# A change to a kernel

A Trainium2 kernel in Tile. Each change is traced through the code before it is run; then its result is given, and at the end why.

## The inputs

From the reference program:

~~~python
D_MODEL = 1024
BATCH = 1
SEQ = 256
DEPTH = 2
HEAD_DIM = 64
D_ATTN = 512
N_ATTN_HEADS = D_ATTN // HEAD_DIM
D_SGU = 512
N_SGU_GROUPS = 4
SGU_GROUP_DIM = D_SGU // N_SGU_GROUPS
CHUNK = 128
D_MIX = D_ATTN + D_SGU
D_IN = 3 * D_ATTN + 2 * D_SGU
D_FF = 2816
DILATED_PATTERNS = ((128, 1), (512, 4), (2048, 16))
ROPE_THETA = 500000.0
ROPE_DIM = HEAD_DIM // 4
EPS = 1e-6
NEG_INF = -1e30
kernel_name = "hybrid_dilated_attn_sgu_macaron"
_first_inputs = setup_inputs
_narrow_inputs = setup_inputs
~~~

The reference program's inputs, by name, type and shape:

~~~text
x: float32 [1, 256, 1024]
norm_ffn1: float32 [2, 1024]
ffn1_w_gate: float32 [2, 1024, 2816]
ffn1_w_up: float32 [2, 1024, 2816]
ffn1_w_down: float32 [2, 2816, 1024]
norm_mix: float32 [2, 1024]
w_in: float32 [2, 1024, 2560]
sgu_ln_g: float32 [2, 512]
sgu_ln_b: float32 [2, 512]
sgu_w: float32 [2, 4, 128, 128]
sgu_b: float32 [2, 4, 128]
out_norm_attn: float32 [2, 512]
out_norm_sgu: float32 [2, 512]
w_out: float32 [2, 1024, 1024]
norm_ffn2: float32 [2, 1024]
ffn2_w_gate: float32 [2, 1024, 2816]
ffn2_w_up: float32 [2, 1024, 2816]
ffn2_w_down: float32 [2, 2816, 1024]
final_norm: float32 [1024]
~~~

## The kernel

This version passes the check below.

~~~python
import math
from contextlib import ExitStack
import numpy as np
import concourse.bass as bass
import concourse.tile as tile
from concourse import mybir
from concourse._compat import with_exitstack
F32 = mybir.dt.float32
F32R = mybir.dt.float32r
AF = mybir.ActivationFunctionType
ALU = mybir.AluOpType
PSUM = bass.MemoryType.PSUM
P = 128
D = 1024
S = 256
NT = S // P
DEPTH = 2
H = 8
DH = 64
DA = 512
DG = 512
NG = 4
FF = 2816
KD = D // P
KF = FF // P
W = 512
NCH = FF // W
REM = FF - NCH * W
ROPE = 16
THETA = 500000.0
EPS = 1e-6
PATTERNS = ((128, 1), (512, 4), (2048, 16))
MASKED = -1e30
NCOL = 36
RAW_BUFS = 3
SPLIT_BUFS = 3
AHEAD = 2
def weight_units():
    units = []
    for l in range(DEPTH):
        for f in ("ffn1", "mix", "ffn2"):
            if f == "mix":
                for c in ((0, 1), (4,), (3,), (2,)):
                    for kk in (0, 1):
                        for cc in c:
                            units.append((l, "w_in", range(4 * kk, 4 * kk + 4), cc))
                for rows in (range(4, 8), range(4)):
                    for d in (0, 1):
                        units.append((l, "w_out", rows, d))
                continue
            for c in range(NCH):
                order = ((0, 0), (1, 0), (0, 1), (1, 1)) if c == 0 else ((0, 0), (0, 1), (1, 0), (1, 1))
                for m, kk in order:
                    units.append((l, f + ("_w_gate", "_w_up")[m], range(4 * kk, 4 * kk + 4), c))
            for kk in (0, 1):
                units.append((l, f + "_rem", range(4 * kk, 4 * kk + 4), 0))
            for d in (0, 1):
                for k0 in range(0, KF, 4):
                    units.append((l, f + "_w_down", range(k0, min(k0 + 4, KF)), d))
    return units
UNITS = weight_units()
@with_exitstack
def trunk_kernel(ctx: ExitStack, tc: tile.TileContext, ws, x, xt, cols, rows, sgw, ident, bias, rot, out):
    nc = tc.nc
    const = ctx.enter_context(tc.tile_pool(name="const", bufs=1))
    wp = ctx.enter_context(tc.tile_pool(name="wp", bufs=SPLIT_BUFS))
    big = ctx.enter_context(tc.tile_pool(name="big", bufs=1))
    act = ctx.enter_context(tc.tile_pool(name="act", bufs=4))
    small = ctx.enter_context(tc.tile_pool(name="small", bufs=4))
    ps_acc = ctx.enter_context(tc.tile_pool(name="ps_acc", bufs=4, space=PSUM))
    ps_tp = ctx.enter_context(tc.tile_pool(name="ps_tp", bufs=2, space=PSUM))
    ps_sc = ctx.enter_context(tc.tile_pool(name="ps_sc", bufs=2, space=PSUM))
    def f32(ap):
        return ap.bitcast(F32)
    offsets = np.concatenate([[0], np.cumsum([P * len(u[2]) * W for u in UNITS])])
    raws, splits = {}, {}
    def load_unit(i):
        n = len(UNITS[i][2])
        t = wp.tile([P, 4 * W], F32, tag="raw", name="raw", bufs=RAW_BUFS)
        src = ws[int(offsets[i]):int(offsets[i + 1])].rearrange("(p f) -> p f", p=P)
        step = W if i == 0 else n * W
        for c in range(0, n * W, step):
            for load in extra.pop((i, c // W), ()):
                load()
            nc.sync.dma_start(t[:, c:c + step], src[:, c:c + step])
        raws[i] = t
    def split_unit(i, before=None):
        n = len(UNITS[i][2])
        raw = raws.pop(i)
        hi = wp.tile([P, 4 * W], F32R, tag="whi", name="whi")
        lo = wp.tile([P, 4 * W], F32R, tag="wlo", name="wlo")
        step = W if i == 0 else 2 * W
        for c in range(0, n * W, step):
            s = slice(c, c + step)
            if before:
                before(c // W)
            nc.scalar.activation(hi[:, s], raw[:, s], AF.Copy)
            nc.vector.tensor_tensor(lo[:, s], raw[:, s], f32(hi[:, s]), op=ALU.subtract)
        splits[i] = hi, lo
    done = {"load": 0, "split": 0, "used": 0}
    def run_ahead(i):
        while done["load"] < min(len(UNITS), i + AHEAD + RAW_BUFS):
            load_unit(done["load"])
            done["load"] += 1
            while done["split"] < min(done["load"], i + AHEAD):
                split_unit(done["split"])
                done["split"] += 1
        while done["split"] < min(done["load"], i + AHEAD):
            split_unit(done["split"])
            done["split"] += 1
    def multiply(acc, lhs, start, stop):
        i = done["used"]
        done["used"] += 1
        run_ahead(i + 1)
        hi, lo = splits.pop(i)
        ks = UNITS[i][2]
        for j, k in enumerate(ks):
            xh, xl = lhs(k)
            wh, wl = hi[:, j * W:(j + 1) * W], lo[:, j * W:(j + 1) * W]
            for t in range(NT):
                s = slice(t * P, (t + 1) * P)
                nc.tensor.matmul(acc[t], xh[:, s], wh, start=start and j == 0, stop=False)
                nc.tensor.matmul(acc[t], xh[:, s], wl, start=False, stop=False)
                nc.tensor.matmul(acc[t], xl[:, s], wh, start=False, stop=stop and j == len(ks) - 1)
    def accumulators(name):
        return [ps_acc.tile([P, W], F32, tag="acc", name=f"{name}{t}") for t in range(NT)]
    xT = {}
    def new_xT():
        return tuple(big.tile([P, KD, S], F32R, tag=f"xT{n}", name=f"xT{n}") for n in "hl")
    cols_sb = const.tile([P, DEPTH * NCOL], F32, name="cols_sb")
    xt_sb = big.tile([P, KD * S], F32, tag="h0", name="xt_sb")
    x_sb = const.tile([P, NT, D], F32, name="x_sb")
    id_sb = const.tile([P, P], F32, name="id_sb")
    rot_sb = const.tile([P, NT, 2, ROPE], F32, name="rot_sb")
    bias_sb = const.tile([P, NT, S], F32, name="bias_sb")
    sgw_sb = const.tile([P, DEPTH, NG, P], F32, name="sgw_sb")
    ln_sb = const.tile([P, DEPTH, 2, DG], F32, name="ln_sb")
    fin_sb = const.tile([P, D], F32, name="fin_sb")
    n_ln = DEPTH * 2 * DG
    def fetch(dst, src):
        return lambda: nc.sync.dma_start(dst, src)
    def fetch_xt(k, n):
        return fetch(xt_sb[:, k * S:(k + n) * S], xt[:, k * S:(k + n) * S])
    extra = {
        (0, 0): [fetch(cols_sb, cols), fetch_xt(0, 1)],
        (0, 1): [fetch_xt(1, 1)],
        (0, 2): [fetch_xt(2, 2)],
        (2, 0): [fetch_xt(4, 4)],
        (3, 0): [fetch(x_sb, x)],
        (4, 0): [fetch(id_sb, ident)],
        (8, 0): [fetch(rot_sb, rot), fetch(bias_sb, bias)],
        (10, 0): [fetch(sgw_sb, sgw)],
        (12, 0): [fetch(ln_sb.rearrange("p a b c -> p (a b c)"), rows[None, :n_ln].to_broadcast([P, n_ln]))],
        (14, 0): [fetch(fin_sb, rows[None, n_ln:].to_broadcast([P, D]))],
    }
    half = const.tile([P, 1], F32, name="half")
    nc.gpsimd.memset(half, -0.5)
    def col(l, c):
        return cols_sb[:, l * NCOL + c:l * NCOL + c + 1]
    def square_sum(dst, src):
        junk = act.tile([P, W], F32, tag="junk", name="junk", bufs=2)
        nc.scalar.activation(junk, src, AF.Square, accum_out=dst)
    def inverse_root(ssq, n, pre=None):
        v = small.tile([P, 3, NT], F32, tag="root", name="root")
        if ssq.shape[2] == 2:
            nc.gpsimd.tensor_tensor(v[:, 0], ssq[:, :, 0], ssq[:, :, 1], op=ALU.add)
            src = v[:, 0]
        else:
            src = ssq[:, :, 0]
        nc.gpsimd.tensor_scalar(v[:, 1], src, 1.0 / n, EPS, op0=ALU.mult, op1=ALU.add)
        nc.gpsimd.tensor_tensor(v[:, 2], v[:, 1], half.to_broadcast([P, NT]), op=ALU.pow)
        return v[:, 2]
    def turn_blocks(dst, src, c):
        to = dst.rearrange("p k (t b j) -> p t k b j", t=NT, b=4)
        frm = src.rearrange("p t (k c i) -> p t k c i", c=4, i=32)
        for b in range(4):
            nc.vector.transpose(to[32 * c:32 * c + 32, :, :, b, :], frm[32 * b:32 * b + 32, :, :, c, :])
    def split_turned(dst_hi, dst_lo, src):
        nc.scalar.activation(dst_hi, src, AF.Copy)
        nc.vector.tensor_tensor(dst_lo, src, f32(dst_hi), op=ALU.subtract)
    def transpose_split(dst_hi, dst_lo, srcs, gain=None):
        for j0 in range(0, len(srcs), 2):
            pt = ps_tp.tile([P, 2, S], F32, tag="tp", name="pt")
            for j in range(2):
                for t in range(NT):
                    nc.tensor.transpose(pt[:, j, t * P:(t + 1) * P], srcs[j0 + j][t], id_sb)
            if gain is None:
                nc.scalar.activation(dst_hi[:, j0:j0 + 2, :], pt, AF.Copy)
                nc.vector.tensor_tensor(dst_lo[:, j0:j0 + 2, :], pt, f32(dst_hi[:, j0:j0 + 2, :]), op=ALU.subtract)
                continue
            for j in range(2):
                g = gain(j0 + j)
                nc.scalar.activation(dst_hi[:, j0 + j, :], pt[:, j], AF.Copy, scale=g)
                nc.vector.scalar_tensor_tensor(dst_lo[:, j0 + j, :], pt[:, j], g, f32(dst_hi[:, j0 + j, :]),
                                               op0=ALU.mult, op1=ALU.subtract)
    class Stream:
        def __init__(self, l, first_col):
            self.l, self.c = l, first_col
            self.hi, self.lo = new_xT()
            self.ssq = small.tile([P, NT, 2], F32, tag="ssq", name="ssq")
        def squares(self, d):
            for t in range(NT):
                square_sum(self.ssq[:, t, d:d + 1], x_sb[:, t, d * W:(d + 1) * W])
        def turn(self, d):
            srcs = [[x_sb[:, t, k * P:(k + 1) * P] for t in range(NT)] for k in range(4 * d, 4 * d + 4)]
            transpose_split(self.hi[:, 4 * d:4 * d + 4], self.lo[:, 4 * d:4 * d + 4], srcs,
                            lambda j: col(self.l, self.c + 4 * d + j))
        def turn_early(self, part):
            if part == 0:
                self.turned = act.tile([P, 4, S], F32, tag="turned", name="turned", bufs=1)
            turn_blocks(self.turned, x_sb[:, :, :W], part)
            if part == 3:
                for k in range(4):
                    g = col(self.l, self.c + k)
                    nc.scalar.activation(self.hi[:, k], self.turned[:, k], AF.Copy, scale=g)
                    nc.vector.scalar_tensor_tensor(self.lo[:, k], self.turned[:, k], g, f32(self.hi[:, k]),
                                                   op0=ALU.mult, op1=ALU.subtract)
        def given(self, k):
            s = slice(k * S, (k + 1) * S)
            g = col(self.l, self.c + k)
            nc.scalar.activation(self.hi[:, k], xt_sb[:, s], AF.Copy, scale=g)
            nc.vector.scalar_tensor_tensor(self.lo[:, k], xt_sb[:, s], g, f32(self.hi[:, k]),
                                           op0=ALU.mult, op1=ALU.subtract)
        def lhs(self, k):
            return self.hi[:, k], self.lo[:, k]
    def first_stream():
        st = Stream(0, 0)
        nothing = small.tile([P, 1], F32, tag="nothing", name="nothing")
        nc.scalar.activation(nothing, half, AF.Silu)
        for i in range(RAW_BUFS):
            load_unit(i)
        split_unit(0, st.given)
        done["load"], done["split"] = RAW_BUFS, 1
        return st
    def ffn(st, nxt, turn_second):
        hT = [[None, None] for _ in range(3)]
        turned = {}
        def h_group(f):
            a = f // 8
            if hT[a][0] is None:
                hT[a] = [big.tile([P, 8, S], F32R, tag=f"h{2 * a + n}", name=f"hT{n}") for n in range(2)]
            return hT[a]
        def h_lhs(f):
            hi, lo = h_group(f)
            return hi[:, f % 8], lo[:, f % 8]
        def h_turn(f0, h, part):
            n = h.shape[2] // P
            if part == 0:
                turned[f0] = act.tile([P, 4, S], F32, tag="turned", name="turned", bufs=1)
            turn_blocks(turned[f0][:, :n], h, part)
            if part == 3:
                for j in range(0, n, 2):
                    hi, lo = h_group(f0 + j)
                    a = (f0 + j) % 8
                    split_turned(hi[:, a:a + 2], lo[:, a:a + 2], turned[f0][:, j:j + 2])
        def gated(gate, w):
            ss = []
            for t in range(NT):
                s = act.tile([P, W], F32, tag="s", name="s")
                nc.scalar.activation(s[:, :w], gate[t], AF.Silu, scale=r[:, t:t + 1])
                ss.append(s)
            return ss
        def product(ss, up, w):
            h = act.tile([P, NT, W], F32, tag="h", name="h", bufs=2)
            for t in range(NT):
                nc.vector.scalar_tensor_tensor(h[:, t, :w], up[t], r[:, t:t + 1], ss[t][:, :w],
                                               op0=ALU.mult, op1=ALU.mult)
            return h[:, :, :w]
        late = None
        for c in range(NCH):
            gate, up = accumulators("gate"), None
            if c == 0:
                multiply(gate, st.lhs, True, False)
                turn_second()
                up = accumulators("up")
                multiply(up, st.lhs, True, False)
                r = inverse_root(st.ssq, D)
                multiply(gate, st.lhs, False, True)
                ss = gated(gate, W)
                multiply(up, st.lhs, False, True)
            else:
                multiply(gate, st.lhs, True, False)
                h_turn(*late, 0)
                multiply(gate, st.lhs, False, True)
                ss = gated(gate, W)
                h_turn(*late, 1)
                up = accumulators("up")
                multiply(up, st.lhs, True, False)
                h_turn(*late, 2)
                multiply(up, st.lhs, False, True)
                h_turn(*late, 3)
            late = (c * W // P, product(ss, up, W))
        both = accumulators("both")
        multiply(both, st.lhs, True, False)
        h_turn(*late, 0)
        h_turn(*late, 1)
        multiply(both, st.lhs, False, True)
        ss = gated([b[:, :REM] for b in both], REM)
        h_turn(*late, 2)
        h_turn(*late, 3)
        late = (NCH * W // P, product(ss, [b[:, REM:] for b in both], REM))
        new = None
        for d in (0, 1):
            acc = accumulators("down")
            for k0 in range(0, KF, 4):
                multiply(acc, h_lhs, k0 == 0, k0 + 4 >= KF)
                if d == 0 and k0 <= 12:
                    h_turn(*late, k0 // 4)
                if d == 1 and k0 <= 12 and new:
                    new.turn_early(k0 // 4)
            for t in range(NT):
                xs = x_sb[:, t, d * W:(d + 1) * W]
                nc.vector.scalar_tensor_tensor(xs, acc[t], 0.5, xs, op0=ALU.mult, op1=ALU.add)
            if d == 0:
                new = nxt()
            new.squares(d)
        return new
    def mixer(l, st, nxt):
        c0 = 8
        rr = None
        acc_q = accumulators("q")
        multiply(acc_q, st.lhs, True, False)
        st.turn(1)
        acc_k = accumulators("k")
        multiply(acc_k, st.lhs, True, False)
        r = inverse_root(st.ssq, D)
        r8 = small.tile([P, NT], F32, tag="r8", name="r8")
        nc.gpsimd.tensor_scalar(r8, r, 1.0 / math.sqrt(DH), 0.0, op0=ALU.mult, op1=ALU.add)
        multiply(acc_q, st.lhs, False, True)
        qk = big.tile([P, NT, 2, W], F32, tag="h0", name="qk")
        for t in range(NT):
            nc.scalar.activation(qk[:, t, 0], acc_q[t], AF.Copy, scale=r8[:, t:t + 1])
        multiply(acc_k, st.lhs, False, True)
        for t in range(NT):
            nc.scalar.activation(qk[:, t, 1], acc_k[t], AF.Copy, scale=r[:, t:t + 1])
        for t in range(NT):
            hv = qk[:, t].rearrange("p a (h e) -> p (a h) e", e=DH)
            ab = act.tile([P, 2, 2 * H, ROPE], F32, tag="ab", name="ab", bufs=2)
            cc = rot_sb[:, t, 0][:, None, :].to_broadcast([P, 2 * H, ROPE])
            sn = rot_sb[:, t, 1][:, None, :].to_broadcast([P, 2 * H, ROPE])
            e = ROPE // 2
            nc.vector.tensor_tensor(ab[:, 0], hv[:, :, :ROPE], cc, op=ALU.mult)
            nc.vector.tensor_tensor(ab[:, 1, :, :e], hv[:, :, e:ROPE], sn[:, :, :e], op=ALU.mult)
            nc.vector.tensor_tensor(ab[:, 1, :, e:], hv[:, :, :e], sn[:, :, e:], op=ALU.mult)
            nc.vector.tensor_tensor(hv[:, :, :ROPE], ab[:, 0], ab[:, 1], op=ALU.add)
        qkT = big.tile([P, 2 * NG, S], F32, tag="h1", name="qkT")
        pr = [big.tile([P, NT, 4, S], F32, tag=f"h{2 + a}", name="pr") for a in range(2)]
        prT = [big.tile([P, 4, 2, S], F32, tag=f"h{4 + a}", name="prT") for a in range(2)]
        mx = small.tile([P, NT, 2, H], F32, tag="mx", name="mx")
        sm = small.tile([P, NT, 2, H], F32, tag="sm", name="sm")
        def scores(a, t):
            bank = [ps_sc.tile([P, 2, S], F32, tag="sc", name="sc") for _ in range(2)]
            for p in range(2):
                for j in range(2):
                    s = slice(j * DH, (j + 1) * DH)
                    nc.tensor.matmul(bank[j][:, p], qkT[s, 2 * a + p, t * P:(t + 1) * P], qkT[s, NG + 2 * a + p, :],
                                     start=True, stop=True)
            for j in range(2):
                for p in range(2):
                    h = 2 * p + j
                    nc.vector.tensor_tensor_reduce(
                        out=pr[a][:, t, h], in0=bank[j][:, p], in1=bias_sb[:, t], scale=1.0, scalar=-3.0e38,
                        op0=ALU.add, op1=ALU.max, accum_out=mx[:, t, 0, 4 * a + h:4 * a + h + 1])
        def softmax(a, t):
            s = slice(4 * a, 4 * a + 4)
            nc.gpsimd.tensor_scalar(mx[:, t, 1, s], mx[:, t, 0, s], -1.0, 0.0, op0=ALU.mult, op1=ALU.add)
            for h in range(4):
                c = 4 * a + h
                nc.scalar.activation(pr[a][:, t, h], pr[a][:, t, h], AF.Exp, bias=mx[:, t, 1, c:c + 1],
                                     accum_out=sm[:, t, 0, c:c + 1])
        def turn_probs(a, part):
            turn_blocks(prT[a].rearrange("p h k s -> p (h k) s"), pr[a].rearrange("p t h s -> p t (h s)"), part)
        acc_g = accumulators("g")
        multiply(acc_g, st.lhs, True, False)
        for a in range(2):
            for j0 in (0, 2):
                pt = ps_tp.tile([P, 2, S], F32, tag="tp", name="pt")
                for j in range(2):
                    for t in range(NT):
                        nc.tensor.transpose(pt[:, j, t * P:(t + 1) * P],
                                            qk[:, t, a, (j0 + j) * P:(j0 + j + 1) * P], id_sb)
                nc.scalar.activation(qkT[:, 4 * a + j0:4 * a + j0 + 2, :], pt, AF.Copy)
        for t in range(NT):
            scores(0, t)
            softmax(0, t)
        multiply(acc_g, st.lhs, False, True)
        for t in range(NT):
            scores(1, t)
            softmax(1, t)
        acc = accumulators("u")
        multiply(acc, st.lhs, True, False)
        vn = [act.tile([P, W], F32, tag="s", name="vn") for _ in range(NT)]
        st6 = small.tile([P, NT, 6], F32, tag="st6", name="st6")
        mv = small.tile([P, NT, 2], F32, tag="mv", name="mv")
        for t in range(NT):
            nc.scalar.activation(vn[t], acc_g[t], AF.Gelu, scale=r[:, t:t + 1])
            nc.vector.bn_stats(st6[:, t], vn[t])
            nc.vector.bn_aggr(mv[:, t], st6[:, t])
        rs = small.tile([P, 2, NT], F32, tag="rs", name="rs")
        nc.gpsimd.tensor_scalar(rs[:, 0], mv[:, :, 1], 1.0, EPS, op0=ALU.mult, op1=ALU.add)
        nc.gpsimd.tensor_tensor(rs[:, 1], rs[:, 0], half.to_broadcast([P, NT]), op=ALU.pow)
        vv = big.tile([P, NT, W], F32, tag="vv", name="vv")
        for t in range(NT):
            nc.vector.tensor_scalar(vn[t], vn[t], mv[:, t, 0:1], rs[:, 1, t:t + 1], op0=ALU.subtract, op1=ALU.mult)
            nc.gpsimd.tensor_tensor(vn[t], vn[t], ln_sb[:, l, 0], op=ALU.mult)
            nc.gpsimd.tensor_tensor(vv[:, t], vn[t], ln_sb[:, l, 1], op=ALU.add)
        multiply(acc, st.lhs, False, True)
        uu = big.tile([P, NT, W], F32, tag="uu", name="uu")
        for t in range(NT):
            nc.scalar.activation(uu[:, t], acc[t], AF.Gelu, scale=r[:, t:t + 1])
        acc = accumulators("v")
        multiply(acc, st.lhs, True, False)
        sg = big.tile([P, NT, W], F32, tag="sg", name="sg")
        for g0 in (0, 2):
            bank = ps_sc.tile([P, 2, NT, P], F32, tag="sc", name="mixed")
            for g in range(2):
                s = slice((g0 + g) * P, (g0 + g + 1) * P)
                nc.tensor.matmul(bank[:, g], sgw_sb[:, l, g0 + g, :], vv[:, :, s], start=True, stop=True)
                nc.vector.scalar_tensor_tensor(sg[:, :, s], bank[:, g], col(l, 32 + g0 + g), uu[:, :, s],
                                               op0=ALU.add, op1=ALU.mult)
        ssq_s = small.tile([P, NT, 1], F32, tag="ssq_s", name="ssq_s")
        for t in range(NT):
            square_sum(ssq_s[:, t], sg[:, t])
        r_s = inverse_root(ssq_s, DG)
        multiply(acc, st.lhs, False, True)
        sgT = big.tile([P, 2, 4, S], F32R, tag="h0", name="sgT")
        transpose_split(sgT[:, 0], sgT[:, 1], [[sg[:, t, j * P:(j + 1) * P] for t in range(NT)] for j in range(4)],
                        lambda j: col(l, 28 + j))
        vs = act.tile([P, NT, W], F32, tag="h", name="v", bufs=2)
        for t in range(NT):
            nc.scalar.activation(vs[:, t], acc[t], AF.Copy, scale=r[:, t:t + 1])
        for a in range(2):
            for c in range(4):
                turn_probs(a, c)
        ssq_a = small.tile([P, NT, 1], F32, tag="ssq_a", name="ssq_a")
        def values():
            aa = []
            for t in range(NT):
                bank = ps_sc.tile([P, H, DH], F32, tag="sc", name="pav")
                for h in range(H):
                    for kt in range(2):
                        nc.tensor.matmul(bank[:, h], prT[h // 4][:, h % 4, kt, t * P:(t + 1) * P],
                                         vs[:, kt, h * DH:(h + 1) * DH], start=kt == 0, stop=kt == 1)
                nc.vector.reciprocal(sm[:, t, 1], sm[:, t, 0])
                a = act.tile([P, W], F32, tag="s", name="a")
                nc.vector.tensor_tensor(a.rearrange("p (h e) -> p h e", e=DH), bank,
                                        sm[:, t, 1][:, :, None].to_broadcast([P, H, DH]), op=ALU.mult)
                square_sum(ssq_a[:, t], a)
                aa.append(a)
            return aa
        def add(acc, d, rt):
            for t in range(NT):
                xs = x_sb[:, t, d * W:(d + 1) * W]
                nc.vector.scalar_tensor_tensor(xs, acc[t], rt[:, t:t + 1], xs, op0=ALU.mult, op1=ALU.add)
        aT = big.tile([P, 2, 4, S], F32R, tag="h1", name="aT")
        def s_lhs(k):
            return sgT[:, 0, k - 4], sgT[:, 1, k - 4]
        def a_lhs(k):
            return aT[:, 0, k], aT[:, 1, k]
        for d in (0, 1):
            acc = accumulators("os")
            multiply(acc, s_lhs, True, True)
            if d == 0:
                aa = values()
                r_a = inverse_root(ssq_a, DA)
            else:
                transpose_split(aT[:, 0], aT[:, 1], [[aa[t][:, j * P:(j + 1) * P] for t in range(NT)] for j in range(4)],
                                lambda j: col(l, 24 + j))
            add(acc, d, r_s)
        new = nxt()
        for d in (0, 1):
            acc = accumulators("oa")
            multiply(acc, a_lhs, True, True)
            add(acc, d, r_a)
            new.squares(d)
            if d == 0:
                new.turn(0)
        return new
    st = st0 = first_stream()
    def turn():
        for k in range(4, KD):
            st0.given(k)
        for d in (0, 1):
            st0.squares(d)
    for l in range(DEPTH):
        st = ffn(st, lambda: Stream(l, 8), turn)
        st = mixer(l, st, lambda: Stream(l, 16))
        last = l == DEPTH - 1
        class Last:
            def __init__(self):
                self.ssq = small.tile([P, NT, 2], F32, tag="ssq", name="ssq")
            squares = Stream.squares
            def turn_early(self, part):
                pass
        st2 = st
        st = ffn(st2, Last if last else (lambda: Stream(l + 1, 0)), lambda: st2.turn(1))
        st1 = st
        turn = lambda: st1.turn(1)
    r = inverse_root(st.ssq, D)
    for t in range(NT):
        for d in (0, 1):
            s = slice(d * W, (d + 1) * W)
            o = act.tile([P, W], F32, tag="s", name="o")
            nc.vector.scalar_tensor_tensor(o, x_sb[:, t, s], r[:, t:t + 1], fin_sb[:, s], op0=ALU.mult, op1=ALU.mult)
            nc.sync.dma_start(out[:, t, s], o)
def _stream(inputs):
    parts = []
    for l, name, ks, c in UNITS:
        if name.endswith("_rem"):
            f = name[:4]
            w = np.concatenate([inputs[f"{f}_w_gate"][l][:, NCH * W:], inputs[f"{f}_w_up"][l][:, NCH * W:]], axis=1)
        else:
            w = inputs[name][l]
        k0, n = ks[0], len(ks)
        block = w[k0 * P:(k0 + n) * P, c * W:(c + 1) * W].reshape(n, P, W).transpose(1, 0, 2)
        parts.append(np.ascontiguousarray(block).reshape(-1))
    return np.concatenate(parts)
def _columns(inputs):
    names = ("norm_ffn1", "norm_mix", "norm_ffn2", "out_norm_attn", "out_norm_sgu", "sgu_b")
    parts = [inputs[n][l].reshape(-1, P).T for l in range(DEPTH) for n in names]
    return np.ascontiguousarray(np.concatenate(parts, axis=1))
def _rotary():
    half = ROPE // 2
    inv = np.float32(THETA) ** (-np.arange(0, ROPE, 2, dtype=np.float32) / np.float32(ROPE))
    ang = np.arange(S, dtype=np.float32)[:, None] * inv[None, :].astype(np.float32)
    cos, sin = np.cos(ang), np.sin(ang)
    t = np.stack([np.concatenate([cos, cos], 1), np.concatenate([-sin, sin], 1)], axis=1)
    return np.ascontiguousarray(t.reshape(NT, P, 2, 2 * half).transpose(1, 0, 2, 3).astype(np.float32))
def _patterns():
    i = np.arange(S)
    gap = i[:, None] - i[None, :]
    n = np.zeros((S, S))
    for window, dil in PATTERNS:
        n += (gap % dil == 0) & (np.abs(gap) // dil <= window // 2 // dil)
    b = np.where(n > 0, np.log(np.maximum(n, 1)), MASKED).astype(np.float32)
    return np.ascontiguousarray(b.reshape(NT, P, S).transpose(1, 0, 2))
def kernel(**inputs):
    import concourse.bacc as _bacc
    from concourse.bass_utils import run_bass_kernel_spmd as _run
    inputs = {k: np.asarray(v) for k, v in inputs.items()}
    xx = inputs["x"].reshape(S, D)
    arrays = {
        "ws": _stream(inputs),
        "x": np.ascontiguousarray(xx.reshape(NT, P, D).transpose(1, 0, 2)),
        "xt": np.ascontiguousarray(xx.T.reshape(KD, P, S).transpose(1, 0, 2)).reshape(P, KD * S),
        "cols": _columns(inputs),
        "rows": np.concatenate([np.concatenate([inputs["sgu_ln_g"][l], inputs["sgu_ln_b"][l]]) for l in range(DEPTH)]
                               + [inputs["final_norm"]]),
        "sgw": np.ascontiguousarray(inputs["sgu_w"].transpose(3, 0, 1, 2)),
        "ident": np.eye(P, dtype=np.float32),
        "bias": _patterns(),
        "rot": _rotary(),
    }
    nc = _bacc.Bacc("TRN2", target_bir_lowering=False, num_devices=1)
    args = [nc.dram_tensor(f"in_{n}", a.shape, mybir.dt.from_np(a.dtype), kind="ExternalInput").ap()
            for n, a in arrays.items()]
    out = nc.dram_tensor("out_0", (P, NT, D), F32, kind="ExternalOutput").ap()
    with tile.TileContext(nc) as tc:
        trunk_kernel(tc, *args, out)
    r = _run(nc, [{f"in_{n}": a for n, a in arrays.items()}], core_ids=[0])
    return np.ascontiguousarray(r.results[0]["out_0"].transpose(1, 0, 2)).reshape(1, S, D)
~~~

## The check

Each version is built for the chip and then run in the instruction-level simulator with its race detector on. The run must end, and the outputs must be finite and agree with the reference within bounds. A version can fail by a data race, a semaphore race, a deadlock, NaN or inf, wrong values, a read of memory that it has not written, or a refusal by the build. The simulator fills memory that was never written with NaN and refuses most reads of bytes that still belong to an earlier tile. Tile gives a tile its slot at its first write; tiles of one tag take their slots in the order in which the code first writes them, while other ready work may be reordered; a deadlock over slots is found when the kernel is built.

## Change 1, to the kernel above

~~~diff
--- before.py
+++ after.py
@@ -555,7 +555,7 @@
     args = [nc.dram_tensor(f"in_{n}", a.shape, mybir.dt.from_np(a.dtype), kind="ExternalInput").ap()
             for n, a in arrays.items()]
     out = nc.dram_tensor("out_0", (P, NT, D), F32, kind="ExternalOutput").ap()
-    with tile.TileContext(nc) as tc:
+    with tile.TileContext(nc, linearize=True) as tc:
         trunk_kernel(tc, *args, out)
     r = _run(nc, [{f"in_{n}": a for n, a in arrays.items()}], core_ids=[0])
     return np.ascontiguousarray(r.results[0]["out_0"].transpose(1, 0, 2)).reshape(1, S, D)
~~~

### Trace

1. The diff has one hunk, in `kernel`. `tile.TileContext(nc)` becomes `tile.TileContext(nc, linearize=True)`. No buffer, bank, shape, index or tag changes. What changes is the freedom to schedule: by its name the flag holds all instructions to the order in which the code writes them. The option's implementation is not printed, so this reading rests on its name.

2. Question: does the code's own order ever write a tile whose slot is freed only by an instruction written later? A reordering schedule can run that later instruction first, while a linear one cannot. Tags with few slots are walked below in code order.

3. Tag `acc`, 4 slots. In `ffn` with c == 0, `gate` and `up` fill 4. For c == 1, `gate` reuses the two slots read by `gated`, called earlier, and `up` reuses the slots read by the earlier `product`. In `mixer`, q and k fill 4, and both are copied to `qk` before g is multiplied. g and u then fill 4. g is read by the `AF.Gelu` into `vn` and u by the one into `uu`, both before v. This closes in code order.

4. Tags `whi` and `wlo`, 3 slots. `multiply` for unit i calls `run_ahead(i + 1)`, which splits while `done["split"] < min(done["load"], i + AHEAD)`, that is up to unit i+2. Live are i, i+1 and i+2, exactly 3. The slot for i+2 was unit i-1's, whose matmuls were written in the previous `multiply`. This closes too.

5. Tag `raw`, `RAW_BUFS = 3`. `first_stream` loads units 0, 1, 2 and splits unit 0, then sets load = 3 and split = 1.
 `multiply` of unit 0 calls `run_ahead(1)`, with load limit 1+2+3 = 6 and split limit 3. `load_unit(3)` takes unit 0's slot, already read by `split_unit(0, st.given)`. Then units 1 and 2 are split. `load_unit(4)` and `load_unit(5)` take the slots of units 1 and 2, which are free. The end state is load = 6, split = 3, with the three slots holding units 3, 4 and 5, all unsplit.

6. The next trip is `multiply` of unit 1, `run_ahead(2)`: load limit 7, split limit 4. The outer loop's first statement is `load_unit(done["load"])`, so unit 6. Its `nc.sync.dma_start(t[:, c:c + step], src[:, c:c + step])` is the first write of a fourth live `raw` tile. It needs unit 3's slot. The readers of unit 3 are `nc.scalar.activation(hi[:, s], raw[:, s], AF.Copy)` and the VectorE subtract in `split_unit(3)`. Those are written only in the inner `while done["split"] < ...`, after `load_unit` returns.
 So in code order the load of 6 stands before the split of 3, while slot reuse requires the split of 3 before the load of 6.

7. Could unit 3 have been split earlier? In `run_ahead(1)` the inner limit was min(load, 3) and split ended at 3, so unit 3 was left out. Could the extra loads interfere or help? `extra.pop((i, c // W), ())` has no entry for (6, 0), and its targets are other tiles. Unit 6 has `n = 4`, so it is a single DMA. Nothing frees unit 3 early.

8. Middle trip: at `multiply` of unit i, load = i+5 and split = i+2 on entry, so units i+2, i+3, i+4 are held and the load of i+5 comes before the split of i+2. The inversion repeats every trip. On the last trips `len(UNITS)` caps the loads and the inversion vanishes, but the first one is met at unit 6.

9. How did the original order survive? There the load of unit 6 waits for a slot while the ready ScalarE and VectorE split of unit 3 is scheduled around it. The `raw` loads must keep order among themselves, but nothing there holds the split of unit 3 behind the load of unit 6, so no cycle forms. Under a fixed linear order this way round is gone: the load cannot be placed without the slot, and the split cannot be placed ahead of the load.

10. Some of the remaining tags in code order: `turned` has 1 slot, and each use ends at part 3 before the next part 0. `h0` passes from `xt_sb` to `hT` after `turn_second()` has read units 4 to 7 of xt. `xTh` and `xTl` are rewritten by `turn_early` or `new.turn(0)` only after all `st.lhs` reads. None of these adds an inversion.

11. Weighing: no arithmetic changes, so values, NaN and races are not the threat. The one certain cycle under code order is the `raw` slot of unit 3, needed by the load of unit 6 in the second `multiply`. The build looks for slot deadlocks and should stop there. The remaining doubt is whether the flag orders less strictly than its name says.

Verdict before the run: it deadlocks (chance of passing: 6 in 100).

### Result

The version deadlocked.

~~~text
DeadlockException: Deadlock detected!
Tile raw_191 (needed by I-192, InstDMACopy from kernel.py::85) is waiting for a slot of tag 'raw' (without tag= or offset=, a tile's tag is its name) of pool 'wp' (bufs=3); all of that tag's slots are held by raw_129, raw_144, raw_147.
If the tiles on a line above must be live at the same time, raise bufs= for their tag or give some of them another tag.
  line 558, in kernel: with tile.TileContext(nc, linearize=True) as tc:
~~~

## Trying a fix

Step 6 found this fault: `raw_191`, first written by I-192, is the load of unit 6. By its account the holders `raw_129`, `raw_144` and `raw_147` are units 3, 4 and 5, filling bufs=3. The repair must write the split of unit 3 before that load.

~~~diff
--- before.py
+++ after.py
@@ -100,13 +100,10 @@
     done = {"load": 0, "split": 0, "used": 0}
     def run_ahead(i):
+        while done["split"] < min(done["load"], i + AHEAD):
+            split_unit(done["split"])
+            done["split"] += 1
         while done["load"] < min(len(UNITS), i + AHEAD + RAW_BUFS):
             load_unit(done["load"])
             done["load"] += 1
-            while done["split"] < min(done["load"], i + AHEAD):
-                split_unit(done["split"])
-                done["split"] += 1
-        while done["split"] < min(done["load"], i + AHEAD):
-            split_unit(done["split"])
-            done["split"] += 1
     def multiply(acc, lhs, start, stop):
         i = done["used"]
~~~

`run_ahead(1)` splits units 1 and 2, then loads 3, 4 and 5 into freed slots. `run_ahead(2)` splits unit 3 into the `whi` and `wlo` slots of unit 0, whose matmuls are already written, then loads unit 6. Later trips repeat this, with three live splits and at most three unsplit `raw` tiles. Space and arithmetic stay the same. The remaining risk is a slot inversion elsewhere that this deadlock hid, but the other tags close in code order. Chance of passing: 91 in 100.

The patched version passed the check.

The pass confirms that writing the splits before the loads cures the deadlock with `linearize=True` kept, and that no other tag's order stops the build; the patched version was not run on a chip. It also moves unit 3's load in the written order: once written before the splits of units 1 and 2, it now follows both. Each later load has to follow the split that frees its slot in any case.

## Why change 1 failed

The deciding rule is the slot limit together with held written order: a load into a reused slot must be written after the last reader of the tile that holds it. The limit comes from `RAW_BUFS`; the flag's meaning is read from its name and fits both runs. Before the change, free scheduling protected the same `run_ahead`, since a ready split could be placed while the load waited.

On a chip. The build stops while the instructions are being ordered, so no program exists and nothing reaches a chip.

The trace in hindsight. Step 6 decided it, on the counts of step 5; recounted, both hold, as does step 4's count of three live split pairs. Steps 1 and 9 rested on a reading of the flag's name, since the implementation is not printed; the result settles that it orders strictly enough to bring about this deadlock. The failing build never reached step 8's later trips. It also said nothing about the tags of steps 3, 4 and 10 or those the trace omits; the patched version, which passes with the flag kept, bears out that none of them stops the build.

To carry over. When a change makes Tile keep written order, walk each tag and check that the last access, read or write, to the tile in every reused slot is written before the next tile's first write. A prefetch loop that loads before it splits can exceed `bufs` by one even though the free scheduler handled it.
